# A change to a kernel

A Trainium2 kernel in raw Bass for eight cores. Each change is traced through the code before it is run; then its result is given, and at the end why.

## The inputs

From the reference program:

~~~python
D_MODEL = 2048
BATCH = 8
SEQ = 2048
DEPTH = 1
DEC_BATCH = 8
DEC_SEQ = 64
PAST_LEN = 1024
CHUNK = 64
Q_BLOCK = 128
FOX_HEADS = 12
FOX_HEAD_DIM = 128
FOX_WIDTH = FOX_HEADS * FOX_HEAD_DIM
CONV_WIDTH = 1536
CONV_K = 3
MEM_TOKENS = 256
MEM_HEADS = 4
MEM_HEAD_DIM = 256
MEM_WIDTH = MEM_HEADS * MEM_HEAD_DIM
N_BRANCH = 3
LN_EPS = 1e-5
NEG_INF = -1e30
DN_ALPHA = (2 * DEPTH) ** 0.25
DN_BETA = (8 * DEPTH) ** -0.25
IN_SIZES = (FOX_WIDTH, FOX_WIDTH, FOX_WIDTH, FOX_HEADS, FOX_WIDTH,
            CONV_WIDTH, CONV_WIDTH, CONV_WIDTH, CONV_WIDTH, MEM_WIDTH, MEM_WIDTH)
IN_WIDTH = 4 * FOX_WIDTH + FOX_HEADS + 4 * CONV_WIDTH + 2 * MEM_WIDTH
kernel_name = "fox_shortconv_memxattn_gated_hybrid_step"
def setup_inputs(seed: int = 0) -> dict:
    key = jax.random.key(seed)
    ks = jax.random.split(key, 24)
    f32 = jnp.float32
    L = DEPTH
    def nrm(k, shape, scale):
        return jax.random.normal(k, shape, f32) * scale
    return {
        "x_prompt": nrm(ks[0], (BATCH, SEQ, D_MODEL), 1.0),
        "x_sample": nrm(ks[1], (DEC_BATCH, DEC_SEQ, D_MODEL), 1.0),
        "mem_prompt": nrm(ks[2], (BATCH, MEM_TOKENS, D_MODEL), 1.0),
        "cache_fox_k": nrm(ks[3], (L, DEC_BATCH, PAST_LEN, FOX_HEADS, FOX_HEAD_DIM), 1.0),
        "cache_fox_v": nrm(ks[4], (L, DEC_BATCH, PAST_LEN, FOX_HEADS, FOX_HEAD_DIM), 1.0),
        "cache_fox_logf": jax.nn.log_sigmoid(nrm(ks[5], (L, DEC_BATCH, PAST_LEN, FOX_HEADS), 1.0) + 3.0),
        "state_conv": nrm(ks[6], (L, DEC_BATCH, CONV_K - 1, CONV_WIDTH), 1.0),
        "cache_mem_k": nrm(ks[7], (L, DEC_BATCH, MEM_TOKENS, MEM_HEADS, MEM_HEAD_DIM), 1.0),
        "cache_mem_v": nrm(ks[8], (L, DEC_BATCH, MEM_TOKENS, MEM_HEADS, MEM_HEAD_DIM), 1.0),
        "w_in": nrm(ks[9], (L, D_MODEL, IN_WIDTH), D_MODEL ** -0.5),
        "fox_bf": jnp.linspace(1.0, 4.0, FOX_HEADS)[None, :] + nrm(ks[10], (L, FOX_HEADS), 0.1),
        "conv_w": nrm(ks[11], (L, CONV_K, CONV_WIDTH), CONV_K ** -0.5),
        "conv_b": nrm(ks[12], (L, CONV_WIDTH), 0.01),
        "w_mem_kv": nrm(ks[13], (L, D_MODEL, 2 * MEM_WIDTH), D_MODEL ** -0.5),
        "w_fox_out": nrm(ks[14], (L, FOX_WIDTH, D_MODEL), FOX_WIDTH ** -0.5 * DN_BETA),
        "w_conv_out": nrm(ks[15], (L, CONV_WIDTH, D_MODEL), CONV_WIDTH ** -0.5 * DN_BETA),
        "w_mem_out": nrm(ks[16], (L, MEM_WIDTH, D_MODEL), MEM_WIDTH ** -0.5 * DN_BETA),
        "w_merge": nrm(ks[17], (L, D_MODEL, N_BRANCH * D_MODEL), D_MODEL ** -0.5),
        "b_merge": nrm(ks[18], (L, N_BRANCH * D_MODEL), 0.01),
        "w_o": nrm(ks[19], (L, D_MODEL, D_MODEL), D_MODEL ** -0.5 * DN_BETA),
        "ln_g": 1.0 + nrm(ks[20], (L, D_MODEL), 0.01),
        "ln_b": nrm(ks[21], (L, D_MODEL), 0.01),
    }
~~~

## The kernel

This version passes the check below. Parts that the changes do not touch are left out, as marked.

~~~python
import collections
import heapq
import numpy as np
import ml_dtypes
import concourse.bass as bass
import concourse.mybir as mybir
from concourse.bass_utils import run_bass_kernel_spmd
F32 = mybir.dt.float32
BF16 = mybir.dt.bfloat16
ALU = mybir.AluOpType
AF = mybir.ActivationFunctionType
PE, ACT, DVE, POOL, SP = "pe", "act", "dve", "pool", "sp"
# ... lines 13 to 27 left out
class Op:
    __slots__ = ("eng", "fn", "deps", "dmasem", "marked", "val")
    def __init__(self, eng, fn):
        self.eng = eng
# ... lines 32 to 36 left out
class Sched:
# ... lines 38 to 47 left out
    def _dep(self, op, prod):
# ... lines 49 to 55 left out
        if prod.eng == op.eng and op.dmasem is None:
            if prod.eng == PE or not self.sync_same:
# ... lines 58 to 60 left out
    def add(self, eng, fn, reads=(), writes=(), dmasem=None):
        op = Op(eng, fn)
        op.dmasem = dmasem
        for r in reads:
            self._dep(op, r.w)
            if r.x:
                for rr in r.r.values():
                    if rr.eng != eng:
# ... lines 69 to 75 left out
        key = dmasem if dmasem is not None else eng
# ... lines 77 to 81 left out
        self.ops[eng].append(op)
        return op
    def emit(self, block, es):
# ... lines 85 to 94 left out
        def run(e, engobj):
            waited = {}
            for op in self.ops[e]:
                need = {}
                for (p, dv) in op.deps:
                    if p.dmasem is not None:
                        key, v = p.dmasem.sem, dv
                    else:
                        key, v = esem[p.eng], p.val
# ... lines 104 to 119 left out
        def _(eng):
            run(PE, eng)
        @block.scalar
        def _(eng):
            run(ACT, eng)
        @block.vector
        def _(eng):
            run(DVE, eng)
        @block.gpsimd
        def _(eng):
            run(POOL, eng)
        @block.sync
        def _(eng):
            run(SP, eng)
# ... lines 134 to 212 left out
SB_LO, SB_HI = 16512, 229376 - 2048
# ... lines 214 to 264 left out
    __slots__ = ("done", "cbs")
    def __init__(self, done=False):
        self.done = done
        self.cbs = []
    def set(self):
        self.done = True
        cbs, self.cbs = self.cbs, []
        for c in cbs:
            c()
def when(flags, fn):
    left = [f for f in flags if not f.done]
    if not left:
        fn()
        return
    n = [len(left)]
    def hit():
        n[0] -= 1
        if n[0] == 0:
            fn()
    for f in left:
        f.cbs.append(hit)
class Em:
    def __init__(self, S):
        self.S = S
        self.t = 0.0
        self.heap = []
        self.n = 0
        self.busy = False
        self.now = 0.0
        self.idle = []
        self.tab = None
        self.lowq = {DVE: collections.deque()}
        self.fr = {e: 0.0 for e in (ACT, DVE, POOL, SP)}
    def cur(self):
        return self.now if self.busy else self.t
    def push(self, tm, fn):
        self.n += 1
        heapq.heappush(self.heap, (tm, self.n, fn))
    def drain(self):
        if self.busy:
            return
        self.busy = True
        while self.heap and self.heap[0][0] <= self.t:
            tm, _, fn = heapq.heappop(self.heap)
            self.now = tm
            fn()
        self.busy = False
    def pe(self, fn, ncols, reads, writes):
        self.S.add(PE, fn, reads=reads, writes=writes)
        c = max(ncols, 60) / 2400.0 + 0.0025
        self.t += c
        self.drain()
        return c
    def pf(self, lat=0.22):
        f = Flag()
        self.later(lat, f.set)
        return f
    def later(self, us, fn):
        self.push(self.cur() + us, fn)
    def op(self, eng, us, fn, reads, writes, then=None, tab=None):
        self.S.add(eng, fn, reads=reads, writes=writes)
        s = max(self.cur(), self.fr[eng])
        if tab is not None and tab != self.tab:
            self.tab = tab
            s += 1.3
        self.fr[eng] = s + us
        if then is not None:
            self.push(s + us + LAT, then)
    def dma(self, eng, fn, reads, writes, sem, us=3.0, then=None, cost=0.4):
        self.S.add(eng, fn, reads=reads, writes=writes, dmasem=sem)
        s = max(self.cur(), self.fr[eng])
        self.fr[eng] = s + (0.55 if eng == POOL else cost)
        if then is not None:
            self.push(s + us, then)
    def low(self, eng, fn, age=AGE):
        q = self.lowq[eng]
        q.append((self.cur(), fn))
        if len(q) == 1:
            self.pump(eng, age)
    def pump(self, eng, age):
# ... lines 345 to 351 stand in the diff
    def settle(self):
        while self.heap:
            self.t = max(self.t, self.heap[0][0])
            self.drain()
    def loop(self, gen, hi=None):
        alive, gate = gen is not None, None
        if hi is not None:
            hi.free = not alive
        while True:
            self.drain()
            if hi is not None and hi.step(False):
                continue
            if alive and (gate is None or gate.done):
                try:
                    gate = next(gen)
                except StopIteration:
                    alive = False
                    if hi is not None:
                        hi.free = True
                continue
            if hi is not None and hi.step(True):
                continue
            if not alive and (hi is None or hi.finished()):
                return
            assert self.heap, "stuck"
            if self.heap[0][0] > self.t + 0.3:
                self.idle.append((self.t, self.heap[0][0] - self.t))
            self.t = max(self.t, self.heap[0][0])
def actd(n):
    return 0.17 + n / 1200.0
def dved(n):
    return 0.157 + n / 960.0
def poold(n):
    return 0.10 + n / 450.0
def chain(*gens):
    for g in gens:
        yield from g
def tt(n0, n):
    return range(n0 // NB2, (n0 + n - 1) // NB2 + 1)
class Pair:
    def __init__(self, kind, arg, srcs):
        self.kind, self.arg, self.srcs = kind, arg, srcs
        self.lf = [[Flag(), Flag()], [Flag(), Flag()]]
        self.s = [Flag() for _ in range(4)]
        self.fin, self.opened = Flag(), Flag()
        self.slot = self.ws = self.wsf = None
        self.split = False
class Slot:
    pass
class Obj:
    pass
class Blk:
    def __init__(self, done=False):
        self.qready = Flag(done)
        self.cqr = Flag(done)
        self.eqe = Flag(done)
        self.started = Flag(done)
        self.sdone = Flag(done)
        self.cqdone = Flag(done)
        self.eqfree = Flag(done)
        self.o6free = Flag(done)
        self.o7free = Flag(done)
        self.accd = Flag(done)
        self.accfree = Flag(done)
        self.rsum = Flag(done)
        self.accm = Flag(done)
        self.nbe = Flag(done)
        self.stored = Flag(done)
        self.lfree = Flag(done)
        self.fin = Flag(done)
        self.sgr = Flag(done)
        self.offpv = Flag(done)
        self.ond = Flag(done)
        self.allpv = Flag(done)
        self.hld = Flag(done)
def build():
    nc = bass.Bass("TRN2", target_bir_lowering=False)
    I = {n: nc.dram_tensor(n, s, dt, kind="ExternalInput").ap() for (n, s, dt) in IN_SPECS}
    O = {n: nc.dram_tensor(n, s, F32, kind="ExternalOutput").ap() for (n, s) in OUT_SPECS}
    cum_scr = nc.dram_tensor("cum_scr", [H, NP + NS], F32).ap()
# ... lines 432 to 456 left out
    S = Sched(nc)
    E = Em(S)
    bank = nc.alloc_psum_tensor("bank", [128, 8, 512], F32)
    bankr = [Res(f"bank{i}", True) for i in range(8)]
    XT0 = SB_LO + 3968
    XS0 = XT0 + 67584
    PS0 = XS0 + 50688
    WS0 = PS0 + 16384
    TT0 = WS0 + 6144
    ES0 = TT0 + 11264
    AT = ES0 + 1408
    C0 = Region(SB, SB_LO, XT0)
# ... lines 469 to 492 left out
    xall = SB.at(XT0, "xT", [128, 6, 16, NB], BF16, [r for rs in r_xT for r in rs])
    xT = [xall[:, b, :, :] for b in range(6)]
    r_xs = [[Res(f"xs{p}_{i}") for i in range(3)] for p in range(3)]
    xs = [SB.at(XS0 + 16896 * p, f"xs{p}", [128, 3, 8, NB], BF16, r_xs[p]) for p in range(3)]
    dq = [0.0]
    def pload(dst, src, reads, writes, sem, mb, then=None):
        S.add(POOL, DMA(dst, src), reads=reads, writes=writes, dmasem=sem)
        s = max(E.cur(), E.fr[POOL])
        E.fr[POOL] = s + 0.55
# ... lines 502 to 524 left out
    for i in range(2):
        t = Slot()
        t.r = [Res(f"T{i}a"), Res(f"T{i}b"), Res(f"T{i}c")]
        t.t = SB.at(TT0 + 5632 * i, f"T{i}", [128, 4, NB], F32, t.r)
# ... lines 529 to 669 left out
    def nj(T, k):
        fr = T.free
        left = [k]
        def hit():
            left[0] -= 1
            if left[0] == 0:
                fr.set()
# ... lines 677 to 1017 left out
        A.on = R.ring("on", 1, [128, 512], F32).items[0]
# ... lines 1019 to 1072 left out
        b.on, b.ron = A.on
# ... lines 1074 to 1470 left out
    def c_ca(c, p):
        def end(T):
            f, fr = T.f, T.free
# ... lines 1474 to 1480 left out
            if p < 2:
                E.op(DVE, 0.9, TT(u[:, 2:706], f[:, 0:704], f[:, 704:1408], ALU.mult), T.r, [ru], fr.set)
            else:
                E.op(POOL, 0.2, COPY(u[:, 642:644], sconvT[:, c, :]), [r_c2], [ru])
                E.op(DVE, 0.85, TT(u[:, 2:642], f[:, 0:640], f[:, 704:1344], ALU.mult), T.r, [ru])
                E.op(DVE, 0.25, TT(u[:, 644:708], f[:, 640:704], f[:, 1344:1408], ALU.mult), T.r, [ru], fr.set)
# ... lines 1487 to 1492 left out
                if k == 0 and p == 2:
                    E.op(POOL, 0.2, COPY(utail[:, c, :], u[:, 640:642]), [ru], [r_ut])
                    E.op(POOL, 0.2, COPY(ustail[:, c, :], u[:, 706:708]), [ru], [r_ut])
            E.later(1.0, lambda: tap(1))
            E.later(2.4, lambda: tap(0))
        return Cons(end)
    def c_cb(c, p):
        def func(k):
            return (AF.Silu, None, []) if k == 0 else (AF.Copy, None, [])
        def mid(T):
            E.op(ACT, 0.45, ACTF(T.t[:, 1, :], T.t[:, 1, :], AF.Silu), [T.r[2]], [T.r[2]], None, AF.Silu)
        def end(T):
            f, fr = T.f, T.free
            y, ry = ylive.pop((c, p))
            if p < 2:
                E.op(DVE, 0.9, TT(f[:, 704:1408], f[:, 704:1408], y[:, 0:704], ALU.mult), T.r + [ry], T.r)
            else:
                E.op(DVE, 0.85, TT(f[:, 704:1344], f[:, 704:1344], y[:, 0:640], ALU.mult), T.r + [ry], T.r)
                E.op(DVE, 0.25, TT(f[:, 1344:1408], f[:, 1344:1408], y[:, 642:706], ALU.mult), T.r + [ry], T.r)
            def po():
                a, ra = a7.next()
                E.op(POOL, 1.7, TT(a[:], f[:, 704:1408], f[:, 0:704], ALU.mult), T.r, [ra],
                     lambda: (fr.set(), late(2.0, a_scr[1][p][:, c, :], a[:], [ra], [r_as[1][p][c]], d_a7[id(ra)])))
            E.later(1.0, po)
        return Cons(end, func, mid)
    def c_wm(g, p):
        u, j = g // 8, g % 8
        def func(k):
            col = 2 * g + k
            return (AF.Sigmoid, bm[:, col:col + 1], [r_c2])
        def mid(T):
            for k in range(2):
                col = 2 * g + k
                E.op(ACT, 0.58, ACTF(T.t[:, 2 * k + 1, :], T.t[:, 2 * k + 1, :], AF.Sigmoid, bias=bm[:, col:col + 1]), [T.r[2], r_c2], [T.r[2]])
        def end(T):
            late(0.8, g_scr[u][j][p], T.t[:], T.r, [r_gs[u][j][p]], T.d[0], T.free.set)
        return Cons(end, func, mid)
    CONS.update({"CA": c_ca, "CB": c_cb, "WM": c_wm})
    mpos = [0]
    def mems(k):
        for _ in range(k):
            if mpos[0] < len(munits):
                b = munits[mpos[0]]
                mpos[0] += 1
                yield from mem_unit(b)
    def one(pr):
        yield from pair_units(pr)
        go()
    def table(fn, then):
        E.op(ACT, 0.2, ACTF(tabt[:, 0:1], ones1[:, 0:1], fn), [r_const], [r_tabt], then, fn)
    def memq(f):
        yield f
        yield from mems(2)
    def silus(c):
        for b in munits[2 * c:2 * c + 2]:
            if b.h >= 2:
                when([b.ld], lambda b=b: E.op(ACT, 0.79, ACTF(b.sg[:], b.sg[:], AF.Silu), [b.rsg], [b.rsg], b.sl.set, AF.Silu))
    for c in range(12):
        f = Flag()
        E.later(2.8 if c else 5.0, lambda: table(AF.Exp, f.set))
        E.loop(one(order3[2 * c]), GenHi(memq(f)))
        E.later(0.7, lambda: table(AF.Silu, None))
        E.later(3.0, lambda c=c: silus(c + 1))
        E.loop(one(order3[2 * c + 1]))
    sdma(O["cvp_o"], utail[:], [r_ut], [], S.dmasem("utail", True))
    sdma(O["cvs_o"], ustail[:], [r_ut], [], S.dmasem("ustail", True))
    AOFF = {}
    for p in range(3):
        AOFF[(0, p)] = XS0 + 16896 * p
        AOFF[(1, p)] = XT0 + 16896 * p
    AOFF[(2, 0)], AOFF[(2, 1)], AOFF[(2, 2)] = AT + 16384, AT + 27648, XT0 + 50688
    a_t = {}
    d_ab = {k: S.dmasem(f"ab{k[0]}_{k[1]}") for k in AOFF}
    def load_a(u, p):
        r = Res(f"a{u}_{p}")
        t = SB.at(AOFF[(u, p)], f"a{u}_{p}", [128, NCH[u], NB2], BF16, [r])
        a_t[(u, p)] = (t, r)
        S.add(SP, DMA(t[:], a_scr[u][p]), reads=r_as[u][p], writes=[r], dmasem=d_ab[(u, p)])
    stream = []
    OUTW = ("w_fox_out", "w_conv_out", "w_mem_out")
# ... lines 1573 to 1579 stand in the diff
        i = len(slots)
        r = Res(f"ring{i}")
        slots.append((SB.at(off, f"ring{i}", [128, 16, 128], BF16, [r]), r, S.dmasem(f"ring{i}")))
        return i
    spos = [0]
    where = {}
    def load_next(si):
        if spos[0] >= len(stream):
            return
        key, src, nk = stream[spos[0]]
        spos[0] += 1
        t, r, d = slots[si]
        where[key] = si
        dst = t[:, 0:nk, :] if nk else t[:].rearrange("p a b -> p (a b)")
        S.add(POOL, DMA(dst, src), writes=[r], dmasem=d)
    def W(key):
        t, r, d = slots[where[key]]
        return t, r
    def Wfree(key, us=2.5):
        si = where.pop(key)
        E.later(us, lambda: load_next(si))
    gb_ = []
    d_g = {}
    def mkg(off):
# ... lines 1604 to 1610 stand in the diff
    gpos = [0]
    gr = Ring(gb_)
    def load_g(k=1):
        for _ in range(k):
            if gpos[0] < len(gseq):
                u, j, p = gseq[gpos[0]]
                t, r = gr.next()
                gl[gpos[0]] = (t, r)
                gpos[0] += 1
                S.add(SP, DMA(t[:], g_scr[u][j // 2][p][:, 2 * (j % 2):2 * (j % 2) + 2, :]), reads=[r_gs[u][j // 2][p]],
                      writes=[r], dmasem=d_g[id(r)])
    def open_g():
        load_a(2, 0)
        for k in range(5):
            mkg(AT + 38912 + 2816 * k)
            load_g()
    def p4f():
        for i, pr in enumerate(order4[:22]):
            yield from pair_units(pr)
            if i == 19:
                lag[0] = 0.5
            if i == 20:
                wsD.t = SB.at(AT + 27648, "wsd", [128, 3, 8, 128], BF16, wsD.r)
                for k in range(4):
                    load_next(mk4(AT + 4096 * k))
                open_g()
            go()
        y, z = order4[22:]
        for p in range(3):
            yield from unit(y, p, c_wm(22, p), p == 2)
            if p == 2:
                pass
            yield from unit(z, p, c_wm(23, p), p == 2)
# ... lines 1644 to 1654 stand in the diff
    rtr = [Res(f"tr{i}") for i in range(3)]
    tr = Ring([(SB.at(o, f"tr{i}", [128, 2, NB], F32, [rtr[i]]), rtr[i]) for i, o in enumerate((TT0, TT0 + 2816, WS0))])
    mbr = Region(SB, WS0 + 2816, TT0).ring("mb", 2, [128, 2 * NB], BF16)
# ... lines 1658 to 1675 stand in the diff
    def mT_load(i):
        n = min(256, NT - 256 * i)
        r = Res(f"mT{i}")
        t0 = 256 * i
        mT[i] = (SB.at(MTOFF[i], f"mT{i}", [128, 16, n], BF16, [r]), r, n)
        S.add(SP, DMA(mT[i][0][:], mb_scr[i]), reads=[r_mb[j][p] for j in range(16) for p in range(t0 // 704, (t0 + n - 1) // 704 + 1)],
              writes=[r], dmasem=d_mTs[i])
    NR = 4
    XOFF = [AT + 27648, XS0 + 33792, XS0 + 41984, XT0 + 58880]
    xq = {}
    x32 = [[None, Res(f"x32{i}")] for i in range(NR)]
    d_x32 = {id(r): S.dmasem(f"x32_{i}") for i, (t, r) in enumerate(x32)}
    d_yo = {id(r): S.dmasem(f"yo_{i}", True) for i, (t, r) in enumerate(x32)}
    def load_x32(tc):
        if tc >= 17:
            return
        t0, tn = TCH[tc]
        e = x32[tc % NR]
        if e[0] is None:
            e[0] = SB.at(XOFF[tc % NR], f"x32{tc}", [128, D], F32, [e[1]])
        t, r = e
        xq[tc] = (t, r)
        src = I["xp"][t0:t0 + tn, :] if tc < 16 else I["xs"]
        S.add(SP, DMA(t[0:tn, :], src), writes=[r], dmasem=d_x32[id(r)])
    for n, (j, p) in enumerate(OU):
        acc_ = None
        for u in range(3):
            b0 = PAIR.next()
            wo, rwo = W(("WO", u, j))
            at, ra = a_t[(u, p)]
            for hf in range(2):
                for k in range(NCH[u]):
                    E.pe(MM(bank[:, b0 + hf, 0:NB], wo[:, k, :], at[:, k, NB * hf:NB * hf + NB], k == 0, k == NCH[u] - 1), NB,
                         [rwo, ra], [bankr[b0 + hf]])
            if p == 2:
                Wfree(("WO", u, j), 0.3)
            load_g()
            g, rg = gl.pop(3 * n + u)
            t, r = tr.next()
            S.add(DVE, TT(t[:], bank[:, b0:b0 + 2, 0:NB], g[:], ALU.mult), reads=[bankr[b0], bankr[b0 + 1], rg], writes=[r])
            if u == 0:
                acc_ = (t, r)
            elif u == 1:
                S.add(DVE, TT(acc_[0][:], acc_[0][:], t[:], ALU.add), reads=[acc_[1], r], writes=[acc_[1]])
            else:
                mb, rmb = mbr.next()
                S.add(DVE, TT(mb[:], acc_[0][:].rearrange("p a b -> p (a b)"), t[:].rearrange("p a b -> p (a b)"), ALU.add), reads=[acc_[1], r], writes=[rmb])
        def out(j=j, p=p, mb=mb, rmb=rmb):
            t0 = 704 * p
            for i in range(t0 // 256, (t0 + 703) // 256 + 1):
                a, b = max(t0, 256 * i), min(t0 + 704, 256 * i + 256)
                S.add(SP, DMA(mb_scr[i][:, j, a - 256 * i:b - 256 * i], mb[:, a - t0:b - t0]), reads=[rmb],
                      writes=[r_mb[j][p]], dmasem=d_mb[id(rmb)])
        E.later(2.0, out)
        if n == len(OU) - 5:
            for k in range(8):
                E.later(4.9 * k, lambda k=k: load_wob(k))
            E.later(6.0, lambda: mT_load(0))
    E.settle()
    r_ln = [Res("lng"), Res("lnb")]
    lng = SB.at(WS0, "lng", [128, D], F32, [r_ln[0]])
    lnb = SB.at(AT + 38912, "lnb", [128, D], F32, [r_ln[1]])
    L0 = Region(SB, WS0 + 8192, TT0 + 5632)
    r_stat = [Res(f"stat{i}") for i in range(3)]
    stats = [L0.tile(f"stats{i}", [128, 4, 6], F32, [r_stat[i]]) for i in range(3)]
    mv_ = [L0.tile(f"mv{i}", [128, 4], F32, [r_stat[i]]) for i in range(3)]
    load_x32(0)
    load_x32(1)
    mT_load(1)
    S.add(SP, DMA(lng[:], I["ln_g"].partition_broadcast(128)), writes=[r_ln[0]], dmasem=S.dmasem("lng"))
    S.add(SP, DMA(lnb[:], I["ln_b"].partition_broadcast(128)), writes=[r_ln[1]], dmasem=S.dmasem("lnb"))
    mT_load(2)
    load_x32(2)
    for i in range(3, 9):
        mT_load(i)
    HB = Ring([(bank[:, i, :], bankr[i]) for i in range(8)])
    def wo_piece(k):
        if k in wob:
            return wob[k][0], wob[k][1]
        t, r = W(("WOB", k))
# ... lines 1756 to 1788 left out
        S.add(DVE, lambda e, o_=m[0:tn, 0:2], i_=stats[s][0:tn, :, :].rearrange("p a b -> p (a b)"): e.bn_aggr(out=o_, in_=i_),
              reads=[r_stat[s]], writes=[r_stat[s]])
        S.add(ACT, ACTF(m[0:tn, 2:3], m[0:tn, 1:2], AF.Sqrt, bias=epsb[0:tn, 0:1]), reads=[r_stat[s], r_const], writes=[r_stat[s]])
        S.add(DVE, lambda e, o_=m[0:tn, 2:3]: e.reciprocal(out=o_, in_=o_), reads=[r_stat[s]], writes=[r_stat[s]])
# ... lines 1793 to 1894 left out
~~~

## The check

Each version is built for the chip and then run in the instruction-level simulator with its race detector on. The run must end, and the outputs must be finite and agree with the reference within bounds. A version can fail by a data race, a semaphore race, a deadlock, NaN or inf, wrong values, a read of memory that it has not written, or a refusal by the build. The simulator fills memory that was never written with NaN and refuses most reads of bytes that still belong to an earlier tile.

## Change 1, to the kernel above

~~~diff
--- before.py
+++ after.py
@@ -345,7 +345,7 @@
         q = self.lowq[eng]
         while q:
             t = self.cur()
-            if self.fr[eng] > t + 0.02 and t - q[0][0] < age:
+            if self.fr[eng] > t + 0.02 and t < q[0][0] + age - 1e-6:
                 self.push(min(self.fr[eng], q[0][0] + age), lambda: self.pump(eng, age))
                 return
             q.popleft()[1]()
@@ -1573,7 +1573,7 @@
     for j in range(16):
         for u in range(3):
             stream.append((("WO", u, j), I[OUTW[u]][j], NCH[u]))
-    for k in range(9, 16):
+    for k in range(8, 16):
         stream.append((("WOB", k), I["w_o"][k], 0))
     slots = []
     def mk4(off):
@@ -1604,7 +1604,7 @@
         r = Res(f"g{len(gb_)}")
         d_g[id(r)] = S.dmasem(f"g{len(gb_)}")
         gb_.append((SB.at(off, f"g{len(gb_)}", [128, 2, NB], F32, [r]), r))
-    OU = [(j, p) for p in range(3) for j in (0, 1)] + [(j, p) for j in range(2, 14) for p in range(3)] \
+    OU = [(j, p) for p in range(3) for j in (0, 1, 2)] + [(j, p) for j in range(3, 14) for p in range(3)] \
         + [(j, p) for p in range(3) for j in (14, 15)]
     gl = {}
     gseq = [(u, j, p) for (j, p) in OU for u in range(3)]
@@ -1644,11 +1644,10 @@
             if p == 0:
                 load_a(0, 0)
                 E.later(8.3, lambda: load_a(1, 0))
-            if p == 1:
-                load_a(0, 1)
     E.loop(p4f())
     for k in range(4):
         load_next(mk4(PS0 + 4096 * k))
+    E.later(5.0, lambda: load_next(mk4(TT0 + 5632)))
     for k in range(2):
         mkg(XT0 + 61952 + 2816 * k)
     load_g()
@@ -1658,18 +1657,18 @@
     d_mb = {id(r): S.dmasem(f"mb{i}") for i, (t, r) in enumerate(mbr.items)}
     PAIR = Ring([0, 2, 4, 6])
     def rest_a():
+        load_a(0, 1)
         load_a(1, 1)
         load_a(2, 1)
     E.later(3.0, rest_a)
     for i in range(3):
-        E.later(9.0 + 5.5 * i, lambda i=i: load_a(i, 2))
+        E.later(20.0 + 8.0 * i, lambda i=i: load_a(i, 2))
     wob = {}
-    WOBOFF = [XS0 + 4096 * i for i in range(4)] + [XT0 + 4096 * i for i in range(4)] + [TT0 + 5632]
+    WOBOFF = [XS0 + 4096 * i for i in range(4)] + [XT0 + 4096 * i for i in range(4)]
     def load_wob(k):
         r = Res(f"wob{k}")
         wob[k] = (SB.at(WOBOFF[k], f"wob{k}", [128, D], BF16, [r]), r)
         S.add(POOL, DMA(wob[k][0][:], I["w_o"][k]), writes=[r], dmasem=S.dmasem(f"wob{k}"))
-    E.later(40.0, lambda: load_wob(8))
     mT = {}
     d_mTs = [S.dmasem(f"mT{i}") for i in range(9)]
     MTOFF = [AT + 16384, XS0 + 16896, XS0 + 16896 + 8192, XT0 + 16896, XT0 + 16896 + 8192, XT0 + 50688, XT0 + 33792, XT0 + 41984, AT + 38912 + 8192]
~~~

### Trace

1. The hunks in order.
- `pump`: the age test becomes `t < q[0][0] + age - 1e-6`. It touches only the emission time of the low-priority DVE queue.
- `stream`: WOB pieces 8..15 instead of 9..15. This touches the ring tiles on the POOL queue.
- `OU`: the opening is p-major over j = 0, 1, 2, and the middle starts at j = 3. This touches the use order of W, a, g and mb.
- `load_a(0, 1)` leaves p4f and goes to `rest_a`. A ninth ring slot appears at TT0+5632, 5.0 us after p4f.
- `load_a(i, 2)` moves from 9.0+5.5i to 20.0+8.0i.
- `WOBOFF` loses its ninth entry, and `load_wob(8)` at 40.0 goes.

2. Addresses. T[i] is `[128, 4, NB]` F32 in 5632 bytes, so NB is 352 and NB2 is 704. XT0 = 16512+3968 = 20480, XS0 = 88064, PS0 = 138752, WS0 = 155136, TT0 = 161280, ES0 = 172544, AT = 173952, SB_HI = 227328. The new slot is 16*128*2 = 4096 bytes, from 166912 to 171008. That lies inside T1 (166912..172544).

3. `pump`. Can the new test lose or spin an event? The retry is pushed at `min(self.fr[eng], q[0][0] + age)`. At the aged time the old subtraction could round below `age` and push the same time again; the new test is false within 1e-6 of that time, so the entry is popped. If `fr` is the minimum, `fr > t + 0.02` fails at that time and the entry is popped as well. Queue order stays first-in, first-out and the dependencies come from `S.add`. The hunk removes a possible spin and adds none.

4. Are there enough ring slots for the new opening? `OU` holds 9 + 33 + 6 = 48 entries, as 6 + 36 + 6 did before. Every (j, p) for j 0..15 occurs once. The opening keeps WO tiles of three j live, 9 tiles. Slots: four at AT+4096k, four at PS0+4096k and the new one, nine in all. The stream starts (0,0),(0,1),(0,2) ... (2,2) in (j,u) order, so the ninth entry, ("WO", u=2, j=2), is loaded by the new slot.

5. Is `where[("WO", 2, 2)]` set before `W` reads it? One n costs (12+12+8)*2 = 64 matmuls of 352/2400+0.0025 = 0.149 us, about 9.55 us. It is read at n = 2, u = 2, about 2*9.55+7.2 = 26 us. The event fires at 5.0 us, since `E.pe` calls `drain`. The lookup succeeds.

6. Later trips. The first frees come at n = 6, 7, 8, which are (0,2), (1,2), (2,2), each through `Wfree(..., 0.3)`. They load j = 3, 4, 5. n = 9 is (3,0), about 28 us after n = 6 starts, so its keys exist. In the middle each j holds three slots and frees them at p = 2, with two further j resident. The last six entries need j = 14 and 15, stream items 42..47. Nine initial loads plus free m load item 8+m counted from 0, so item 47 comes at free 39, in j = 12. All are resident at n = 42.

7. Are the WOB entries all loaded? The stream has 48 + 8 = 56 items. Item 55 needs free 47, and 48 frees occur; `E.settle()` runs the last events. The 48th finds `spos[0] >= len(stream)` and returns. `wo_piece(8)` finds no 8 in `wob` and goes to `W(("WOB", 8))`, which exists. `load_wob` is called only for `range(8)`, which matches the eight entries of `WOBOFF`. The destination is `"p a b -> p (a b)"`, as for pieces 9..15. The semaphore ring8 replaces wob8, so the count does not move.

8. Does T1 still have work unemitted when `SB.at(TT0 + 5632)` runs? This matters because a store added after the new tile would not be among its dependencies. Formerly the region was taken at 40 us. T slots appear to alternate. The tr tiles take T0's bytes immediately after the loop, which fits T0 belonging to unit y, p2 and T1 to the last unit, z, p2. `E.loop` can return with heap events pending, so T1's evacuation and store may still be pending at time 0.

9. Count of that tail. Bank-ready is 0.22 us. The ACT evacuations of about 0.56 each end by about 1.3. `mid` is 2*0.58 = 1.16 on ACT, so near 2.5 plus two LAT. `end` then calls `late(0.8, g_scr..., T.free.set)`, so the store is emitted at roughly 3.4 to 4 us. The slot is opened at 5.0 us. The bodies of `late`, the evacuation and LAT are left out, so this margin of about 1 us is an estimate. Once emitted, the SP store is a reader of T1's bytes and the ring8 load takes its dependency through the `Res` list at `SB.at`.

10. What else sits at 166912..171008 later? `L0` is `Region(SB, WS0 + 8192, TT0 + 5632)`, which ends exactly at 166912. lng is WS0..WS0+8192 and tr ends at TT0+5632. The old wob8 held the same 4096 bytes to the end. No overlap among the printed tiles.

11. The a tiles. `load_a(0, 1)` at 3.0 us writes XS0+16896, after the last p = 1 reader on PE. Its first use is now n = 3, about 28.6 us, so `a_t[(0, 1)]` is present. `load_a(i, 2)` is emitted at 20, 28 and 36 us; first uses start at n = 6, 57.3 us. (2,2) spans XT0+50688..61952, ending where the extra g tiles begin. (2,1) at AT+27648 reuses wsD at 3.0 us as before, after its matmuls were emitted.

12. Could the SP queue form a cycle? A g load waits for a DVE reader of its slot, which waits for PE, which needs a tiles. Each a(i,2) is queued at SP at 20..36 us, ahead of any g load that needs an n = 6 product. `rest_a` waits for p4f's PE reads and the a_scr stores, all earlier work. On POOL, ring8's first load waits only for T1's last ACT writes, its store and old readers; later ring loads wait for PE reads of tiles already loaded. No edge points forward.

13. Gate order. `gseq` is built from `OU` and consumed by `gl.pop(3 * n + u)`, so both shift together. The first six entries are unchanged. The seventh is (0, 2, 0), reading `r_gs[0][1][0]`. The last written pairs, 22 and 23, are u = 2, j = 12..15, reached far later. Six loads against seven slots, with one more `load_g()` before each pop, leave the slot being popped intact.

14. The tail. At n = 43 both p = 0 entries (14,0) and (15,0) are done, so `load_wob` over a(0,0) and a(1,0) follows their last readers. 16384 bytes fit in 16896. `mT_load(0)` at 6.0 follows `out` of n = 43 at 2.0, and its `r_mb[j][0]` list covers all sixteen j.

15. Weighing. The changes agree with each other: nine live tiles, nine slots, 56 stream items and 48 frees. The riskiest new access is the ring8 load over T1. `E.later(5.0, lambda: load_next(mk4(TT0 + 5632)))` places it after the estimated 3.4 to 4 us store of the last gate unit. If that estimate were wrong, the fault would be a race or overwritten T1 bytes. The forecast is a pass.

Verdict before the run: it passes the check (chance of passing: 85 in 100).

### Result

The version passed the check. It also gave the right result on a Trainium2 chip.

## Why change 1 passed

A near version failed with a data race:

~~~text
RaceCondition: Single-core race (core 0)
WRITE(ring8_113_155) without proper synchronization with prior op WRITE(T1_27_69) which is Activation instruction #2457, but this WRITE is only synchronized with Activation instructions through #2455. The current op is SDMA packets on SWDGE queue 0 (qPoolDynamic) engines 0,1,2,3,4,5,6,7,8,9,10,11,12,13,14,15 (#396 on engine 0).
Prior Instruction I-28747 : ACT Activation out=[dt.float32@T1_27_69_set+352:[[1408, 128], [1, 352]]] in=[dt.float32@T1_27_69_set+352:[[1408, 128], [1, 352]], dt.float32@bm_8_50_set+46:[[48, 128], [1, 1]], 1, 0] func=ActivationFunctionType.Sigmoid  update:S[prog_act]++1
[cut]
~~~

From that version to this one:

~~~diff
--- before.py
+++ after.py
@@ -1648,5 +1648,5 @@
     for k in range(4):
         load_next(mk4(PS0 + 4096 * k))
-    load_next(mk4(TT0 + 5632))
+    E.later(5.0, lambda: load_next(mk4(TT0 + 5632)))
     for k in range(2):
         mkg(XT0 + 61952 + 2816 * k)
~~~

The easiest place to break was ring8, the new tile at TT0+5632. It takes 166912..171008, inside T1 (166912..172544). T1 still carries the last gate unit when `E.loop(p4f())` returns.

`S.add` records dependencies only on instructions already added. A load added before T1's last accesses therefore gets no wait on them.

The near version called `load_next(mk4(TT0 + 5632))` at once. Its message names a WRITE of ring8 against a WRITE of T1 by Activation instruction #2457, while the load was synchronized only through #2455. That instruction, I-28747, is an in-place Sigmoid at offset 352 with a bias from `bm`. It is the k = 0 trip of `mid` in `c_wm`, on `T.t[:, 1, :]`.

`E.later(5.0, lambda: load_next(mk4(TT0 + 5632)))` moves the call behind the pending `mid` and `end` events in emission order, so the `Res` list of T1 then holds the Sigmoids and the store to `g_scr`. The load waits on them by semaphore. The 5.0 is model time and matters only for emission order.

The rule comes from the code (`S.add` with `_dep`) and the message. That the store too would have raced in the near version is likely; the message names only the Sigmoid.

The trace in hindsight. The forecast was right. No step's conclusion proved false. Step 3 overstates one detail: where `fr` is the minimum, another DVE `E.op` may raise `self.fr[eng]` before the retry, and `pump` then pushes the event again at a later time instead of popping; the age limit still bounds this, so there is no spin.

Steps 8 and 9 decided it: T1's tail may be unemitted when the loop ends, and 5.0 us falls after it.

Step 8 rested on a guess about which unit holds T1. Step 9 rested on the left-out bodies of `late`, the evacuation and LAT, and said so. The near version's message settles the first doubt: T1's Sigmoid was added after a load emitted at once. The pass shows that 5.0 is late enough, though not that the store is emitted at 3.4 to 4 us.

Recounted and holding: 48 `OU` entries, nine slots, 56 stream items with item 55 at free 47, and seven g slots with six loads.

To carry over. When a change places a new tile over a buffer whose last uses are emitted by deferred callbacks, check that the new load is added after all of them, since a scheduler that tracks only added instructions cannot wait for later ones.
